# A change to a kernel

A Trainium2 kernel in Tile for eight cores. Each change is traced through the code before it is run; then its result is given, and at the end why.

## The inputs

From the reference program:

~~~python
D_MODEL = 1024
BATCH = 1
SEQ = 1024
DEPTH = 1
GRID_W = 64
CTX_LEN = 256
N_MOD = 6
EPS = 1e-6
NEG_INF = -1e30
HEAD_DIM = 64
NA_WIDTH = D_MODEL // 2
NA_HEADS = NA_WIDTH // HEAD_DIM
LRU_WIDTH = D_MODEL // 4
LRU_HEADS = 4
LRU_BLOCK = LRU_WIDTH // LRU_HEADS
SC_WIDTH = D_MODEL - NA_WIDTH - LRU_WIDTH
COL_Q = 0
COL_K = COL_Q + NA_WIDTH
COL_V = COL_K + NA_WIDTH
COL_RX = COL_V + NA_WIDTH
COL_RG = COL_RX + LRU_WIDTH
COL_SB = COL_RG + LRU_WIDTH
COL_SC = COL_SB + SC_WIDTH
COL_SX = COL_SC + SC_WIDTH
IN_WIDTH = COL_SX + SC_WIDTH
LRU_CONV = 4
LRU_CONV_LEFT = 2
RG_C = 8.0
SC_CONV = 3
SC_CONV_LEFT = 1
WIN_R = 8
WIN_C = 16
Q_COLS = 16
K_COLS = 32
N_EXPERTS = 16
N_GROUPS = 4
E_PER_GROUP = N_EXPERTS // N_GROUPS
TOP_K = 2
D_EXPERT = 512
kernel_name = 'hybrid_na_rglru_shortconv_moe_dit'
~~~

The reference program's inputs, by name, type and shape, before any split over the cores:

~~~text
x: bfloat16 [1, 1024, 1024]
c: bfloat16 [1, 1024]
ctx: bfloat16 [1, 256, 1024]
c_ctx: bfloat16 [1024]
w_ada: bfloat16 [1, 1024, 6144]
b_ada: bfloat16 [1, 6144]
norm_mix_g: bfloat16 [1, 1024]
w_in: bfloat16 [1, 1024, 2816]
lru_conv_w: bfloat16 [1, 4, 256]
lru_conv_b: bfloat16 [1, 256]
rg_w: bfloat16 [1, 2, 2, 4, 64, 64]
rg_b: bfloat16 [1, 2, 2, 256]
rg_lam: bfloat16 [1, 2, 256]
na_rpb: bfloat16 [1, 8, 15, 31]
sc_conv_w: bfloat16 [1, 3, 256]
sc_conv_b: bfloat16 [1, 256]
mix_out_g: bfloat16 [1, 1024]
w_out: bfloat16 [1, 1024, 1024]
norm_ffn_g: bfloat16 [1, 1024]
w_router: bfloat16 [1024, 16]
b_router: bfloat16 [16]
w_gate: bfloat16 [1, 16, 1024, 512]
w_up: bfloat16 [1, 16, 1024, 512]
w_down: bfloat16 [1, 16, 512, 1024]
final_g: bfloat16 [1024]
~~~

## The kernel

This version passes the check below. Parts that the changes do not touch are left out, as marked.

~~~python
import numpy as np
import ml_dtypes
import concourse.bass as bass
from concourse import mybir
from concourse.libnrt import PhysicalAddress, get_dma_mask_from_physical, logical_to_physical_core_id
A = mybir.AluOpType
F = mybir.ActivationFunctionType
X = mybir.AxisListType.X
bf = mybir.dt.bfloat16
f32 = mybir.dt.float32
f32r = mybir.dt.float32r
ALL = ("core_a", "core_b", "hbm")
G8 = [list(range(8))]
CAP = 40
ROUNDS = ((40, 16), (56, 40), (96, 40))
NEG = -1e30
NARM = 512
DBG = False
def input_shard_spec():
    return {
        "x": (None, ALL, None),
        "ctx": (None, ALL, None),
# ... lines 23 to 39 left out
COLCLS = [0, 1, 1, 2]
def _consts():
# ... lines 42 to 48 left out
    iota = np.tile(np.arange(1, CAP + 1), (128, 1))
# ... lines 50 to 60 left out
    for rh in range(2):
        for cb in (0, 1, 3):
            m = np.full((8, 16, 12, 32), NEG)
            for r_ in range(8):
                row = rh * 8 + 7 - r_
                r0 = min(max(row - 4, 0), 8)
                for c_ in range(16):
                    col = cb * 16 + 15 - c_
                    c0 = min(max(col - 8, 0), 48)
                    for j in range(12):
                        kr = rh * 4 + j
                        if r0 <= kr < r0 + 8:
                            lo = c0 - KC0[cb]
                            m[r_, c_, j, lo : lo + 16] = 0
            masks[:, rh * 3 + COLCLS[cb], :] = m.reshape(128, 384)
    return pack, b16(sel), b16(masks)
def kernel(tc, ins, outs):
    nc = tc.nc
    V, S, P, T, Y = nc.vector, nc.scalar, nc.gpsimd, nc.tensor, nc.sync
# ... lines 80 to 84 left out
    def dbg(name, ap, shape, dt):
        if DBG:
            d = nc.dram_tensor(name, list(shape), dt)
            Y.dma_start(out=d[:], in_=ap)
    with tc.sbuf_pool(name="per", bufs=1) as per, tc.psum_pool(name="ps", bufs=2) as ps:
        def mm():
            return ps.tile([128, 512], f32, tag="mm", name="mm")
        def big():
            return ps.tile([128, 1024], f32, tag="s", name="s")
        def tt():
            return ps.tile([128, 1024], bf, tag="t", name="t")
        def tf():
            return ps.tile([128, 512], f32, tag="t", name="tf")
        x_sb = per.tile([128, 1024], bf, name="x_sb")
        idt = per.tile([128, 128], bf, name="idt")
        pack = per.tile([128, pack_np.shape[1] - 128], bf, name="pack")
        wo = per.tile([128, 8, 1024], bf, name="wo")
        wg = per.tile([128, 2, 8, 512], bf, name="wg")
        wu0 = per.tile([128, 8, 512], bf, name="wu0")
        g2b = per.tile([128, 1024], f32, name="g2b")
        af = per.tile([128, 8], f32, name="af")
        sf = per.tile([128, 8], f32, name="sf")
        g5b = per.tile([128, 1024], bf, name="g5b")
        vT = per.tile([128, 64], f32, name="vT")
        vT2 = per.tile([128, 16], f32, name="vT2")
        mhalf = per.tile([128, 1], f32, name="mhalf")
        wrA = per.tile([128, 8, 16], f32, name="wrA")
        cb16 = per.tile([128, 16], f32, name="cb16")
        yr = per.tile([128, 8, 128], f32, name="yr")
# ... lines 114 to 119 left out
        identf = per.tile([128, 128], f32, name="identf")
        with tc.sbuf_pool(name="ea", bufs=1) as ea:
            with tc.sbuf_pool(name="e0", bufs=1) as e0:
                ctx_sb = e0.tile([32, 1024], bf, name="ctx_sb")
                vr = e0.tile([64, 128], bf, name="vr")
                vr2 = e0.tile([16, 128], bf, name="vr2")
                wi_raw = e0.tile([128, 2816], bf, name="wi_raw")
                wa = e0.tile([128, 2048], bf, name="wa")
                wa2 = e0.tile([128, 4096], bf, name="wa2")
                sel = ea.tile([128, 64], bf, name="sel")
                V.memset(vr[:], 0.0)
                rs = ea.tile([128, 2], f32, name="rs")
                V.memset(rs[:], 0.0)
                vrb = ea.tile([16, 128], bf, name="vrb")
                V.memset(vr2[:], 0.0)
                rb = ea.tile([1, 832], bf, name="rb")
# ... lines 136 to 153 left out
                rb_d = nc.dram_tensor("rb_d", [832], bf)
                Y.dma_start(out=rb_d[:].unsqueeze(0), in_=rb[:])
                tb = ea.tile([128, 6, 384], bf, name="tb")
# ... lines 157 to 161 left out
                rgw = ea.tile([128, 2, 2, 32], bf, name="rgw")
# ... lines 163 to 165 left out
                ms = ea.tile([128, 2], f32, name="ms")
                junk = e0.tile([128, 1024], bf, name="junk")
# ... lines 168 to 179 left out
                for h in range(2):
                    xs_ = e0.tile([128, 4, 160], bf, name=f"xs{h}")
# ... lines 182 to 184 left out
                    xT.append(ea.tile([128, 8, 640], bf, name=f"xr{h}"))
                def xk(k):
                    return xT[k // 4][:, :, (k % 4) * 160 : (k % 4) * 160 + 160]
                pv = tt()
                T.transpose(pv[:, 0:64], vr[:], ident[0:64, 0:64])
                V.tensor_copy(vT[:], pv[:, 0:64])
                th = ea.tile([128, 2], f32, name="th")
                condf = ea.tile([128, 2], f32, name="condf")
                cond = ea.tile([128, 2, 2], bf, name="cond")
# ... lines 194 to 201 left out
                msend = ea.tile([128, 32], f32, name="msend")
# ... lines 203 to 206 left out
                v2 = ea.tile([128, 16], f32, name="v2")
                V.tensor_copy(v2[:], pv[:, 0:16])
                V.tensor_copy(vT2[:], pv[:, 16:32])
                hb = ea.tile([64, 2], f32, name="hb")
                V.tensor_scalar(out=hb[:], in0=v2[0:64, 5:7], scalar1=0.5, scalar2=None, op0=A.mult)
                sp = ea.tile([64, 4], f32, name="sp")
# ... lines 213 to 218 left out
                sp4 = ea.tile([64, 1], f32, name="sp4")
                V.tensor_scalar(out=sp4[:], in0=sp[:, 3:4], scalar1=-4.0, scalar2=None, op0=A.mult)
                ws = e0.tile([128, 8, 384], bf, name="ws")
# ... lines 222 to 229 left out
                wr = e0.tile([128, 8, 384], bf, name="wr")
                mr = ea.tile([128, 8, 32], f32, name="mr")
                rsg = ea.tile([128, 8, 2], f32, name="rsg")
                with tc.collective(replica_groups=G8, shared_outs=[xT[0][:], xT[1][:], wr[:], mr[:], rsg[:]], sems=5) as cc:
                    AG = "R p f -> S p R f"
# ... lines 235 to 238 left out
                    i4 = cc.remote_dma_broadcast_einops(xT[1][:], xs[1][:].rearrange("p k t -> p (k t)"), remote_sem=cc.sems[4], repeat=AG)
                    cc.wait_inc(cc.sems[0], i0, acquire=[xT[0][:]])
                    cc.wait_inc(cc.sems[1], i1, acquire=[rsg[:]])
                    cc.wait_inc(cc.sems[2], i2, acquire=[mr[:]])
                    cc.wait_inc(cc.sems[3], i3, acquire=[wr[:]])
                    cc.wait_inc(cc.sems[4], i4, acquire=[xT[1][:]])
                rsr = ea.tile([128, 8, 160], f32, name="rsr")
                prs = [tf(), tf()]
# ... lines 247 to 251 left out
                m48 = ea.tile([128, 2, 48], f32, name="m48")
                mred = ea.tile([128, 32], f32, name="mred")
# ... lines 254 to 260 left out
                am = ea.tile([128, 2, 8], f32, name="am")
                shb = ea.tile([128, 2, 8, 2], bf, name="shb")
                V.scalar_tensor_tensor(out=am[:], in0=m48[:, :, 8:16], scalar=1.0, in1=vT[:, 56:64].unsqueeze(1).to_broadcast([128, 2, 8]), op0=A.add, op1=A.mult)
                V.tensor_copy(shb[:, :, :, 0], m48[:, :, 0:8])
                V.tensor_tensor(out=shb[:, :, :, 1], in0=m48[:, :, 0:8], in1=shb[:, :, :, 0], op=A.subtract)
                def gate(ap):
                    V.tensor_scalar(out=ap, in0=am[0 : ap.shape[0], 0, 0:1], scalar1=0.0, scalar2=None, op0=A.mult)
                mk = ea.tile([128, 6, 384], bf, name="mk")
# ... lines 269 to 285 left out
                wl = ea.tile([128, 2, 8, 384], bf, name="wl")
                wc = ea.tile([128, 2, 8, 256], bf, name="wc")
# ... lines 288 to 296 left out
            with tc.sbuf_pool(name="e1", bufs=1, reuse_waits="tile") as e1, tc.sbuf_pool(name="wk", bufs=2, reuse_waits="tile") as wk:
                Qhh = e1.tile([128, 8, 128], bf, name="Qhh")
                Qlo = e1.tile([128, 8, 128], bf, name="Qlo")
                Kst = e1.tile([128, 1280], bf, name="Kst")
                KW = e1.tile([128, 4, 16, 32], bf, name="KW")
                VW = e1.tile([64, 4, 16, 32], f32, name="VW")
                VTc = e1.tile([64, 256], f32, name="VTc")
                ones = e1.tile([128, 128], bf, name="ones")
                VO = e1.tile([128, 18, 128], f32, name="VO")
                P.memset(ones[:], 1.0)
                P.memset(VO[:, :, 64:128], 1.0)
                RXs = e1.tile([128, 1027], bf, name="RXs")
                RXc = e1.tile([128, 259], bf, name="RXc")
                gel = e1.tile([32, 1024], f32, name="gel")
                sb_ = e1.tile([32, 1024], f32, name="sb_")
                CX = e1.tile([32, 1026], f32, name="CX")
                ysend = e1.tile([128, 1024], f32, name="ysend")
                for t_, a, b in ((RXs, 0, 2), (RXs, 1026, 1027), (RXc, 0, 2), (RXc, 258, 259), (CX, 0, 1), (CX, 1025, 1026)):
                    P.memset(t_[:, a:b], 0.0)
                def proj(out, w, c0, c1, rhs):
                    for z in range(2):
                        for k in range(8):
                            T.matmul(out, lhsT=w[:, z, k, c0:c1], rhs=rhs(k), start=z == 0 and k == 0, stop=z == 1 and k == 7)
                def split(dst, src, bias):
                    S.activation(dst[64:128], src, F.Identity, bias=bias)
                    V.scalar_tensor_tensor(out=dst[0:64], in0=src, scalar=bias, in1=dst[64:128], op0=A.add, op1=A.subtract)
                def ksplit(t0, n, ut, bias):
                    S.activation(Kst[0:64, t0 : t0 + n], ut[0:64, 0:n], F.Identity, bias=bias)
                    V.scalar_tensor_tensor(out=Kst[64:128, t0 : t0 + n], in0=ut[0:64, 0:n], scalar=bias, in1=Kst[0:64, t0 : t0 + n], op0=A.add, op1=A.subtract)
                rsc = rsr[:, :, 128:160]
                def lat_mm(i, h):
                    pu = mm()
                    proj(pu[:], wl, i * 128, i * 128 + 128, lambda k: xk(k)[:, h * 4 : h * 4 + 4, 0:128])
                    return pu
                def lat(i, pus=None):
                    for h in range(2):
                        t0 = h * 512
                        pu = pus[h] if pus else lat_mm(i, h)
                        ut = wk.tile([128, 512], f32, name="ut")
# ... lines 336 to 375 left out
                msend2 = ea.tile([128, 32], f32, name="msend2")
                V.tensor_reduce(out=msend2[:], in_=pm[:, 0:64].rearrange("p (m a) -> p m a", a=2), axis=X, op=A.add)
                mr2 = ea.tile([128, 8, 32], f32, name="mr2")
                with tc.collective(replica_groups=G8, shared_outs=[mr2[:]], sems=1) as cc:
                    (recv,) = cc.sems
                    inc = cc.remote_dma_broadcast_einops(mr2[:], msend2[:], remote_sem=recv, repeat="R p f -> S p R f")
                    cc.wait_inc(recv, inc, acquire=[mr2[:]])
                bu = ea.tile([128, 5], f32, name="bu")
                bu2 = ea.tile([128, 5], f32, name="bu2")
# ... lines 385 to 390 left out
                ut = wk.tile([128, 512], f32, name="ut")
                V.tensor_tensor(out=ut[64:128, 0:256].rearrange("p (r t) -> p r t", t=32), in0=pu[64:128, 0:256].rearrange("p (r t) -> p r t", t=32), in1=rsc[64:128], op=A.mult)
                split(RXc[:, 2:258], ut[64:128, 0:256], bu[64:128, 4:5])
                diag = e1.tile([128, 4, 128], bf, name="diag")
                for k in range(4):
                    P.tensor_scalar(out=diag[:, k, :], in0=addi, scalar1=v2[:, k : k + 1], scalar2=None, op0=A.mult)
                rx = e1.tile([128, 1280], bf, name="rx")
# ... lines 398 to 403 left out
                bb = e1.tile([64, 1280], f32, name="bb")
                ti = e1.tile([64, 1280], f32, name="ti")
                tr = e1.tile([64, 1280], f32, name="tr")
                sq = e1.tile([64, 1280], f32, name="sq")
# ... lines 408 to 433 left out
                ut = wk.tile([128, 512], f32, name="ut")
# ... lines 435 to 450 left out
                def scores(i):
# ... lines 452 to 459 left out
                    nm = wk.tile([128, 1], f32, name="nm")
                    V.tensor_reduce(out=nm[:], in_=s[:, 256:896], axis=X, op=A.max, negate=True)
                    dg = wk.tile([128, 128], bf, name="dg")
                    V.tensor_scalar(out=dg[:], in0=ident, scalar1=nm[:], scalar2=None, op0=A.mult)
                    return dg
                def attend(i, dg, yp):
# ... lines 466 to 475 left out
                    pT = wk.tile([128, 640], f32, name="pT")
# ... lines 477 to 481 left out
                for i in range(8):
                    if i % 4 == 0:
                        yp = mm()
                    if i < 7:
                        dgs.append(scores(i + 1))
                    attend(i, dgs[i], yp)
                    rh, cb = i // 4, i % 4
                    y_ = yp[:, cb * 128 : cb * 128 + 128]
                    rc = wk.tile([64, 128], f32, name="rc")
                    V.reciprocal(rc[:], y_[64:128, :])
                    V.tensor_tensor(
                        out=ysend[0:64, rh * 512 : rh * 512 + 512].rearrange("p (r b c) -> p b r c", r=8, b=4)[:, cb],
                        in0=y_[0:64, ::-1].rearrange("p (r c) -> p r c", c=16),
                        in1=rc[:, ::-1].rearrange("p (r c) -> p r c", c=16),
# ... lines 496 to 499 left out
                hr = bb[0:32, 0:1024]
                S.copy(hr, hh[32:64, 256:1280][:, ::-1])
                P.tensor_tensor(out=hr, in0=hr, in1=hh[0:32, 256:1280], op=A.add)
                V.tensor_tensor(out=ysend[64:96, :], in0=hr, in1=gel[:], op=A.mult)
                sc = e1.tile([32, 1024], f32, name="sc")
                V.tensor_scalar(out=sc[:], in0=CX[:, 0:1024], scalar1=v2[0:32, 8:9], scalar2=v2[0:32, 11:12], op0=A.mult, op1=A.add)
                for k in (1, 2):
                    V.scalar_tensor_tensor(out=sc[:], in0=CX[:, k : k + 1024], scalar=v2[0:32, 8 + k : 9 + k], in1=sc[:], op0=A.mult, op1=A.add)
                V.tensor_tensor(out=ysend[96:128, :], in0=sc[:], in1=sb_[:], op=A.mult)
                dbg("d_ysend", ysend[:], [128, 1024], f32)
                with tc.collective(replica_groups=G8, shared_outs=[yr[:]], sems=1) as cc:
                    (recv,) = cc.sems
                    inc = cc.remote_dma_broadcast_einops(yr[:], ysend[:], remote_sem=recv, rearrange="R p (S f) -> S p R f")
                    cc.wait_inc(recv, inc, acquire=[yr[:]])
                mred2 = ea.tile([128, 32], f32, name="mred2")
                V.tensor_reduce(out=mred2[:], in_=mr2[:].rearrange("p r c -> p c r"), axis=X, op=A.add)
                V.tensor_tensor(out=m48[:, 0, 16:48], in0=mred2[:], in1=vT[:, 24:56], op=A.add)
                m48b = ea.tile([128, 8], bf, name="m48b")
                V.tensor_copy(m48b[:], m48[:, 0, 40:48])
                V.tensor_copy(sf[:], m48[:, 0, 24:32])
                for ci, dst in enumerate((g2b, g5b)):
                    pr = big()
                    for k in range(8):
                        if ci == 0:
                            T.matmul(pr[:, k * 128 : k * 128 + 128], lhsT=m48[:, 0, 16 + k : 17 + k].to_broadcast([128, 128]), rhs=identf[:], start=True, stop=True)
                        else:
                            T.matmul(pr[:, k * 128 : k * 128 + 128], lhsT=m48b[:, k : k + 1].to_broadcast([128, 128]), rhs=ident, start=True, stop=True)
                    for h in range(2):
                        S.copy(dst[:, h * 512 : h * 512 + 512], pr[:, h * 512 : h * 512 + 512])
            V.tensor_copy(wo[:, 0, 0:1], bu[:, 0:1])
            V.tensor_copy(wu0[:, 0, 0:1], bu[:, 0:1])
            for j in range(2):
                V.tensor_copy(wg[:, j, 0, 0:1], bu[:, 0:1])
            for (a, n, lo) in ((0, 64, 0), (64, 32, 512), (96, 32, 768)):
                Y.dma_start(out=wo[a : a + n], in_=ins["w_out"][0, lo : lo + 8 * n].rearrange("(r p) d -> p r d", p=n))
            for j in range(2):
                Y.dma_start(out=wg[:, j], in_=ins["w_gate"][0, j].rearrange("(k p) n -> p k n", p=128))
                if j == 0:
                    Y.dma_start(out=wu0[:], in_=ins["w_up"][0, 0].rearrange("(k p) n -> p k n", p=128))
            wrb = ea.tile([128, 8, 16], bf, name="wrb")
            wrf = ea.tile([128, 8, 16], f32, name="wrf")
            Y.dma_start(out=wrb[:], in_=ins["w_router"][:].rearrange("(k p) e -> p k e", p=128))
            P.tensor_copy(wrf[:], wrb[:])
            V.scalar_tensor_tensor(out=af[:], in0=m48[:, 0, 32:40], scalar=1.0, in1=vT2[:, 0:8], op0=A.add, op1=A.mult)
            P.tensor_tensor(out=wrA[:], in0=wrf[:], in1=af[:].unsqueeze(2).to_broadcast([128, 8, 16]), op=A.mult)
            brt = ea.tile([1, 16], bf, name="brt")
            Y.dma_start(out=brt[:], in_=ins["b_router"][:].unsqueeze(0))
            pcr = mm()
            for k in range(8):
                T.matmul(pcr[0:1, 0:16], lhsT=m48[:, 0, 24 + k : 25 + k], rhs=wrf[:, k, :], start=k == 0, stop=k == 7)
            crow = ea.tile([1, 16], f32, name="crow")
            V.tensor_tensor(out=crow[:], in0=pcr[0:1, 0:16], in1=brt[:], op=A.add)
            onesf = ea.tile([1, 128], f32, name="onesf")
            V.memset(onesf[:], 1.0)
            pcr2 = mm()
            T.matmul(pcr2[:, 0:16], lhsT=onesf[:], rhs=crow[:], start=True, stop=True)
            V.tensor_copy(cb16[:], pcr2[:, 0:16])
        with tc.sbuf_pool(name="la", bufs=1, reuse_waits="tile") as la, tc.sbuf_pool(name="lw", bufs=2, reuse_waits="tile") as lw:
            wd = la.tile([128, 8, 1024], bf, name="wd")
            wu1 = la.tile([128, 8, 512], bf, name="wu1")
            fgb = la.tile([128, 1024], bf, name="fgb")
            for ap in (wu1[:, 0, 0:1], wd[:, 0, 0:1], wd[:, 4, 0:1], fgb[:, 0:1]):
                V.tensor_scalar(out=ap, in0=yr[:, 0, 0:1], scalar1=0.0, scalar2=None, op0=A.mult)
            Y.dma_start(out=wu1[:], in_=ins["w_up"][0, 1].rearrange("(k p) n -> p k n", p=128))
            for j in range(2):
                Y.dma_start(out=wd[:, 4 * j : 4 * j + 4], in_=ins["w_down"][0, j].rearrange("(k p) n -> p k n", p=128))
            Y.dma_start(out=fgb[:], in_=ins["final_g"][:].partition_broadcast(128))
            y2 = la.tile([128, 8, 128], f32r, name="y2")
            grpf = la.tile([128, 128], f32r, name="grpf")
            P.tensor_copy(grpf[:], grp)
            S.activation(y2[:, 0:4], yr[:, 0:4], F.Square)
            V.tensor_tensor(out=y2[:, 4:8], in0=yr[:, 4:8], in1=yr[:, 4:8], op=A.mult)
            pg = mm()
            for r in range(8):
                T.matmul(pg[:, 0:128], lhsT=grpf[:], rhs=y2[:, r, :], start=r == 0, stop=r == 7)
            rg = la.tile([128, 128], f32, name="rg")
            V.tensor_scalar(out=rg[:], in0=pg[:, 0:128], scalar1=1e-6, scalar2=None, op0=A.add)
            S.activation(rg[:], rg[:], F.Sqrt)
            warm = la.tile([128, 1], f32, name="warm")
            S.activation(warm[:], rg[:, 0:1], F.Exp, scale=0.0)
            V.reciprocal(rg[:], rg[:])
            yh = la.tile([128, 2, 8, 128], bf, name="yh")
            yf = la.tile([128, 8, 128], f32, name="yf")
            for r in range(8):
                V.scalar_tensor_tensor(out=yf[:, r, :], in0=yr[:, r, :], scalar=vT2[:, 8 + r : 9 + r], in1=rg[:], op0=A.mult, op1=A.mult)
                S.copy(yh[:, 0, r, :], yf[:, r, :])
                V.tensor_tensor(out=yh[:, 1, r, :], in0=yf[:, r, :], in1=yh[:, 0, r, :], op=A.subtract)
            x1 = la.tile([128, 1024], f32, name="x1")
            st = la.tile([128, 12], f32, name="st")
            jk = la.tile([128, 1024], bf, name="jk")
            x1T = la.tile([128, 1024], f32, name="x1T")
            pieces = ((0, 512), (512, 256), (768, 256))
            for i, (o, w_) in enumerate(pieces):
                o_ = slice(o, o + w_)
                po = mm()
                for r in range(8):
                    for z in range(2):
                        T.matmul(po[:, 0:w_], lhsT=yh[:, z, r, :], rhs=wo[:, r, o_], start=z == 0 and r == 0, stop=z == 1 and r == 7)
                V.tensor_tensor(out=x1[:, o_], in0=po[:, 0:w_], in1=g2b[:, o_], op=A.mult)
                V.tensor_tensor(out=x1[:, o_], in0=x1[:, o_], in1=x_sb[:, o_], op=A.add)
                S.activation(jk[:, o_], x1[:, o_], F.Square, accum_out=st[:, 8 + i : 9 + i])
                px = tf()
                for k in range(w_ // 128):
                    T.transpose(px[:, k * 128 : k * 128 + 128], x1[:, o + k * 128 : o + k * 128 + 128], identf[:])
                (V.tensor_copy if i == 2 else S.copy)(x1T[:, o_], px[:, 0:w_])
            dbg("d_x1", x1[:], [128, 1024], f32)
            V.tensor_reduce(out=st[:, 0:1], in_=st[:, 8:11], axis=X, op=A.add)
            V.tensor_scalar(out=st[:, 1:2], in0=st[:, 0:1], scalar1=1 / 1024, scalar2=1e-6, op0=A.mult, op1=A.add)
            P.tensor_tensor(out=st[:, 1:2], in0=st[:, 1:2], in1=mhalf[:], op=A.pow)
            pl = big()
            for k in range(8):
                T.matmul(pl[:, 0:16], lhsT=x1T[:, k * 128 : k * 128 + 128], rhs=wrA[:, k, :], start=k == 0, stop=k == 7)
            lg = la.tile([128, 4, 4], f32, name="lg")
            lgv = lg[:].rearrange("p a b -> p (a b)")
            V.scalar_tensor_tensor(out=lgv, in0=pl[:, 0:16], scalar=st[:, 1:2], in1=cb16[:], op0=A.mult, op1=A.add)
            h2 = la.tile([128, 1024], bf, name="h2")
            P.tensor_scalar(out=h2[:], in0=x1[:], scalar1=st[:, 1:2], scalar2=None, op0=A.mult)
            dbg("d_lg", lgv, [128, 16], f32)
            V.tensor_reduce(out=st[:, 2:3], in_=lgv, axis=X, op=A.max, negate=True)
            ex = la.tile([128, 4, 4], f32, name="ex")
            S.activation(ex[:].rearrange("p a b -> p (a b)"), lgv, F.Exp, bias=st[:, 2:3])
            m1 = la.tile([128, 4], f32, name="m1")
            m2 = la.tile([128, 4], f32, name="m2")
            e2 = la.tile([128, 4, 4], f32, name="e2")
            es = la.tile([128, 4, 4], f32, name="es")
            gs = la.tile([128, 4], f32, name="gs")
            sl = la.tile([128, 4, 4], f32, name="sl")
            wt = la.tile([128, 4, 4], f32, name="wt")
            V.tensor_reduce(out=m1[:], in_=lg[:], axis=X, op=A.max)
            V.tensor_tensor(out=e2[:], in0=lg[:], in1=m1[:].unsqueeze(2).to_broadcast([128, 4, 4]), op=A.is_equal)
            V.scalar_tensor_tensor(out=e2[:], in0=e2[:], scalar=NEG, in1=lg[:], op0=A.mult, op1=A.add)
            V.tensor_reduce(out=m2[:], in_=e2[:], axis=X, op=A.max)
            V.tensor_tensor(out=sl[:], in0=lg[:], in1=m2[:].unsqueeze(2).to_broadcast([128, 4, 4]), op=A.is_ge)
            V.tensor_tensor(out=es[:], in0=ex[:], in1=sl[:], op=A.mult)
            V.tensor_reduce(out=gs[:], in_=es[:], axis=X, op=A.add)
            V.tensor_reduce(out=st[:, 3:4], in_=gs[:], axis=X, op=A.max)
            V.tensor_scalar(out=gs[:], in0=gs[:], scalar1=st[:, 3:4], scalar2=None, op0=A.is_ge)
            slb = la.tile([128, 16], bf, name="slb")
            slb3 = slb[:].rearrange("p (a b) -> p a b", a=4)
            V.tensor_tensor(out=slb3, in0=sl[:], in1=gs[:].unsqueeze(2).to_broadcast([128, 4, 4]), op=A.mult)
            pp_ = mm()
            T.matmul(pp_[:, 0:16], lhsT=upper, rhs=slb[:], start=True, stop=True)
            p1 = la.tile([128, 16], bf, name="p1")
            V.scalar_tensor_tensor(out=p1[:], in0=pp_[:, 0:16], scalar=1.0, in1=slb[:], op0=A.add, op1=A.mult)
            def dispatch(pb, n):
                D = []
                for h in range(2):
                    D_ = la.tile([128, 8, n], bf, name=f"D{h}")
                    V.tensor_tensor(
                        out=D_[:],
                        in0=iota[:, 0:n].unsqueeze(1).to_broadcast([128, 8, n]),
                        in1=pb[:, h * 8 : h * 8 + 8].unsqueeze(2).to_broadcast([128, 8, n]),
                        op=A.is_equal,
                    )
                    D.append(D_)
                return D
# ... lines 656 to 659 left out
            onesb = la.tile([128, 128], bf, name="onesb")
# ... lines 661 to 663 left out
            cm = la.tile([128, 1], f32, name="cm")
            V.tensor_reduce(out=cm[:], in_=pcn[:, 0:16], axis=X, op=A.max)
            cmr = la.tile([128, 8], f32, name="cmr")
            cmi = la.tile([128, 1], mybir.dt.int32, name="cmi")
            def moe_send(base, n, with_counts):
                if base:
                    pb1 = la.tile([128, 16], bf, name="pb1")
                    V.tensor_scalar(out=pb1[:], in0=p1[:], scalar1=-float(base), scalar2=None, op0=A.add)
                    D = dispatch(pb1, n)
                else:
                    D = D_first
                xg = []
                for hf in range(2):
                    xd = la.tile([128, 8, 4, 2 * n], bf, name=f"xd{hf}")
                    for d4 in range(4):
                        dt_ = hf * 4 + d4
                        pd = (mm(), big())
                        for h in range(2):
                            T.matmul(pd[h][:, 0 : 8 * n], lhsT=h2[:, dt_ * 128 : dt_ * 128 + 128], rhs=D[h][:], start=True, stop=True)
                        for h in range(2):
                            src = pd[h][:, 0 : 8 * n].rearrange("p (s f) -> p s f", s=4)
                            dst = xd[:, h * 4 : h * 4 + 4, d4, :]
                            if h == 0:
                                V.tensor_scalar(out=dst, in0=src, scalar1=af[:, dt_ : dt_ + 1], scalar2=sf[:, dt_ : dt_ + 1], op0=A.mult, op1=A.add)
                            else:
                                S.activation(dst, src, F.Identity, bias=sf[:, dt_ : dt_ + 1], scale=af[:, dt_ : dt_ + 1])
                    xg_ = la.tile([128, 8, 8 * n], bf, name=f"xg{hf}")
                    outs_ = [xg_[:]] + ([cmr[:]] if with_counts and hf == 0 else [])
                    with tc.collective(replica_groups=G8, shared_outs=outs_, sems=len(outs_)) as cc:
                        inc = cc.remote_dma_broadcast_einops(xg_[:], xd[:].rearrange("p s d f -> p s (d f)"), remote_sem=cc.sems[0], rearrange="R p S f -> S p R f")
                        if len(outs_) > 1:
                            inc2 = cc.remote_dma_broadcast_einops(cmr[:].unsqueeze(2), cm[:], remote_sem=cc.sems[1], repeat="R p f -> S p R f")
                        cc.wait_inc(cc.sems[0], inc, acquire=[xg_[:]])
                        if len(outs_) > 1:
                            cc.wait_inc(cc.sems[1], inc2, acquire=[cmr[:]])
                    xg.append(xg_)
                return xg, D
            def moe_weights(n, D, wt_, x=""):
                tiles = [(o, min(16, n - o)) for o in range(0, n, 16)]
                nt = len(tiles)
                Wt = la.tile([128, 2 * nt, 128], bf, name=f"Wt{x}")
                for j in range(2):
                    pw = tt()
                    Dw = la.tile([128, 8 * n], bf, name=f"Dw{j}")
                    for (o, z) in tiles:
                        for h in range(2):
                            P.tensor_tensor(
# ... lines 711 to 714 left out
                            )
                    for t, (o, z) in enumerate(tiles):
                        T.transpose(pw[0 : 8 * z, t * 128 : t * 128 + 128], Dw[:, 8 * o : 8 * o + 8 * z], ident)
                        V.tensor_copy(Wt[0 : 8 * z, j * nt + t, :], pw[0 : 8 * z, t * 128 : t * 128 + 128])
                return Wt, tiles
            def moe_expert(j, n, xg, tiles, x=""):
                nt = len(tiles)
                hid = la.tile([128, 4, 8 * n], bf, name=f"hid{j}")
                for m in range(4):
                    pgu = big()
                    for w_, o in ((wg[:, j], 0), ((wu0, wu1)[j], 512)):
                        for k in range(8):
                            d0 = (k % 4) * 2 * n + j * n
                            T.matmul(pgu[:, o : o + 8 * n], lhsT=w_[:, k, m * 128 : m * 128 + 128], rhs=xg[k // 4][:, :, d0 : d0 + n], start=k == 0, stop=k == 7)
                    sg = lw.tile([128, 8 * n], bf, name="sg")
                    S.activation(sg[:], pgu[:, 0 : 8 * n], F.Silu)
                    for (o, z) in tiles:
                        V.tensor_tensor(
                            out=hid[:, m, 8 * o : 8 * o + 8 * z].rearrange("p (r s) -> p r s", r=8),
                            in0=sg[:].rearrange("p (r s) -> p r s", r=8)[:, :, o : o + z],
                            in1=pgu[:, 512 : 512 + 8 * n].rearrange("p (r s) -> p r s", r=8)[:, :, o : o + z],
                            op=A.mult,
                        )
                ye = la.tile([128, nt, 1024], bf, name=f"ye{j}")
                for t, (o, z) in enumerate(tiles):
                    for h in range(2):
                        pq = mm()
                        for m in range(4):
                            T.matmul(pq[0 : 8 * z, :], lhsT=hid[:, m, 8 * o : 8 * o + 8 * z], rhs=wd[:, j * 4 + m, h * 512 : h * 512 + 512], start=m == 0, stop=m == 3)
                        V.tensor_tensor(out=ye[0 : 8 * z, t, h * 512 : h * 512 + 512], in0=pq[0 : 8 * z, :], in1=g5b[0 : 8 * z, h * 512 : h * 512 + 512], op=A.mult)
                yg_ = la.tile([128, nt, 1024], bf, name=f"yg{j}{x}")
                nf = n // 16
                with tc.collective(replica_groups=G8, shared_outs=[yg_[:]], sems=1) as cc:
                    (recv,) = cc.sems
                    inc = cc.remote_dma_broadcast_einops(
                        yg_[:, 0:nf].rearrange("p t d -> p (t d)"), ye[:, 0:nf].rearrange("p t d -> p (t d)"), remote_sem=recv, rearrange="R (S a) f -> S (R a) f"
                    )
                    if n % 16:
                        q = 8 * (n % 16)
                        inc = inc + cc.remote_dma_broadcast_einops(yg_[0:q, nf], ye[0:q, nf], remote_sem=recv, rearrange="R (S a) f -> S (R a) f")
                    cc.wait_inc(recv, inc, acquire=[yg_[:]])
                return yg_
            def moe_combine(j, yg, Wt, tiles):
                nt = len(tiles)
                pf = big()
                for h in range(2):
                    for t in range(nt):
                        q = 8 * tiles[t][1]
                        T.matmul(pf[:, h * 512 : h * 512 + 512], lhsT=Wt[0:q, j * nt + t, :], rhs=yg[0:q, t, h * 512 : h * 512 + 512], start=t == 0, stop=t == nt - 1)
                return pf
            def add(pf):
                for h in range(2):
                    V.tensor_tensor(out=x1[:, h * 512 : h * 512 + 512], in0=pf[:, h * 512 : h * 512 + 512], in1=x1[:, h * 512 : h * 512 + 512], op=A.add)
            def moe_extra(rounds):
                base, n = rounds[0]
                xg, D = moe_send(base, n, False)
                Wx, tx = moe_weights(n, D, wtv, "x")
                for j in range(2):
                    add(moe_combine(j, moe_expert(j, n, xg, tx, "x"), Wx, tx))
                if rounds[1:]:
                    with tc.If(peak > rounds[1][0]):
                        moe_extra(rounds[1:])
            wtv = wt[:].rearrange("p a b -> p (a b)")
            xg, D = moe_send(0, CAP, True)
            wt2 = la.tile([128, 16], f32, name="wt2")
            one = la.tile([128, 1], f32, name="one")
            V.tensor_reduce(out=cmi[:], in_=cmr[:], axis=X, op=A.max)
            V.tensor_scalar(out=one[:], in0=cmr[:, 0:1], scalar1=0.0, scalar2=1.0, op0=A.mult, op1=A.add)
            V.tensor_scalar(out=wt2[:], in0=wtv, scalar1=one[:], scalar2=None, op0=A.mult)
            tiles = [(o, min(16, CAP - o)) for o in range(0, CAP, 16)]
            yg0 = moe_expert(0, CAP, xg, tiles)
            Wt, tiles = moe_weights(CAP, D, wt2[:])
            yg1 = moe_expert(1, CAP, xg, tiles)
            add(moe_combine(0, yg0, Wt, tiles))
            peak = nc.values_load(cmi[0:1, 0:1], min_val=0, max_val=128, skip_runtime_bounds_check_because="a count of 128 tokens")
            def finish():
                pf = moe_combine(1, yg1, Wt, tiles)
                st2 = la.tile([128, 4], f32, name="st2")
                x2 = la.tile([128, 1024], f32, name="x2")
                for h in range(2):
                    o_ = slice(h * 512, h * 512 + 512)
                    V.tensor_tensor(out=x2[:, o_], in0=pf[:, o_], in1=x1[:, o_], op=A.add)
                    S.activation(jk[:, o_], x2[:, o_], F.Square, accum_out=st2[:, h : h + 1])
                    (P, V)[h].tensor_tensor(out=x1[:, o_], in0=x2[:, o_], in1=fgb[:, o_], op=A.mult)
                V.tensor_tensor(out=st2[:, 2:3], in0=st2[:, 0:1], in1=st2[:, 1:2], op=A.add)
                V.tensor_scalar(out=st2[:, 2:3], in0=st2[:, 2:3], scalar1=1 / 1024, scalar2=1e-6, op0=A.mult, op1=A.add)
                P.tensor_tensor(out=st2[:, 2:3], in0=st2[:, 2:3], in1=mhalf[:], op=A.pow)
                ob = [la.tile([128, 256], bf, name=f"ob{q}") for q in range(4)]
                for q in range(4):
                    o_ = slice(q * 256, q * 256 + 256)
                    if q % 2 == 0:
                        V.tensor_scalar(out=ob[q][:], in0=x1[:, o_], scalar1=st2[:, 2:3], scalar2=None, op0=A.mult)
                    else:
                        S.activation(ob[q][:], x1[:, o_], F.Copy, scale=st2[:, 2:3])
                oe = [la.tile([128, 7, 256], bf, name=f"oe{q}") for q in range(4)]
                rows = outs[0][0].rearrange("(r p) d -> p r d", p=128)
                with tc.collective(replica_groups=G8, shared_outs=[t[:] for t in oe], sems=4) as cc:
                    for arm in tc.SwitchCoreId([mybir.EngineType.Pool, mybir.EngineType.SP], n=NARM):
                        rank = arm.logical % 8
                        root = logical_to_physical_core_id(arm.logical - rank, arm.node_id_4)
                        dst = PhysicalAddress.from_phys(root, node_id=arm.node_id_4)
                        mask = lambda core: get_dma_mask_from_physical(core, root)
                        if rank:
                            for q in range(4):
                                cc.remote_dma(oe[q][:, rank - 1, :], ob[q][:], remote_sem=cc.sems[q], pid=dst.pnc, routing_id=dst.rid, dma_engine_mask=mask(arm.pa.phys))
                        else:
                            chip = [logical_to_physical_core_id(arm.logical + r, arm.node_id_4) for r in range(1, 8)]
                            cc.wait_entry_barrier(synchronizes=[oe[0][:]])
                            for q in range(4):
                                Y.dma_start(out=rows[:, 0, q * 256 : q * 256 + 256], in_=ob[q][:])
                            for q in range(4):
                                cc.wait_inc(cc.sems[q], sum(mask(c).bit_count() for c in chip), acquire=[oe[q][:]])
                                Y.dma_start(out=rows[:, 1:8, q * 256 : q * 256 + 256], in_=oe[q][:])
            with tc.If(peak > CAP, preferred_fallthrough_block=False) as branch:
# ... lines 829 to 833 left out
~~~

## The check

Each version is built for the chip and then run in the instruction-level simulator with its race detector on. The run must end, and the outputs must be finite and agree with the reference within bounds. A version can fail by a data race, a semaphore race, a deadlock, NaN or inf, wrong values, a read of memory that it has not written, or a refusal by the build. The simulator fills memory that was never written with NaN and refuses most reads of bytes that still belong to an earlier tile. Tile gives a tile its slot at its first write; tiles of one tag take their slots in the order in which the code first writes them, while other ready work may be reordered; a deadlock over slots is found when the kernel is built.

## Change 1, to the kernel above

~~~diff
--- before.py
+++ after.py
@@ -95,6 +95,10 @@
             return ps.tile([128, 1024], bf, tag="t", name="t")
         def tf():
             return ps.tile([128, 512], f32, tag="t", name="tf")
+        def keep_clock(lhsT, n):
+            pk = mm()
+            for _ in range(n):
+                T.matmul(pk[0:16, :], lhsT=lhsT, rhs=x_sb[:, 0:512], start=True, stop=True)
         x_sb = per.tile([128, 1024], bf, name="x_sb")
         idt = per.tile([128, 128], bf, name="idt")
         pack = per.tile([128, pack_np.shape[1] - 128], bf, name="pack")
@@ -511,6 +515,9 @@
                     (recv,) = cc.sems
                     inc = cc.remote_dma_broadcast_einops(yr[:], ysend[:], remote_sem=recv, rearrange="R p (S f) -> S p R f")
                     cc.wait_inc(recv, inc, acquire=[yr[:]])
+                wb1 = ea.tile([128, 16], bf, name="wb1")
+                P.tensor_copy(wb1[:], ysend[:, 0:16])
+                keep_clock(wb1[:], 8)
                 mred2 = ea.tile([128, 32], f32, name="mred2")
                 V.tensor_reduce(out=mred2[:], in_=mr2[:].rearrange("p r c -> p c r"), axis=X, op=A.add)
                 V.tensor_tensor(out=m48[:, 0, 16:48], in0=mred2[:], in1=vT[:, 24:56], op=A.add)
@@ -572,16 +579,19 @@
             pg = mm()
             for r in range(8):
                 T.matmul(pg[:, 0:128], lhsT=grpf[:], rhs=y2[:, r, :], start=r == 0, stop=r == 7)
-            rg = la.tile([128, 128], f32, name="rg")
-            V.tensor_scalar(out=rg[:], in0=pg[:, 0:128], scalar1=1e-6, scalar2=None, op0=A.add)
-            S.activation(rg[:], rg[:], F.Sqrt)
-            warm = la.tile([128, 1], f32, name="warm")
-            S.activation(warm[:], rg[:, 0:1], F.Exp, scale=0.0)
-            V.reciprocal(rg[:], rg[:])
+            rg = la.tile([128, 3, 128], f32, name="rg")
+            V.tensor_scalar(out=rg[:, 0], in0=pg[:, 0:128], scalar1=1e-6, scalar2=None, op0=A.add)
+            S.activation(rg[:, 1], rg[:, 0], F.Sqrt)
+            V.reciprocal(rg[:, 2], rg[:, 1])
+            warm = la.tile([128, 16], bf, name="warm")
+            S.activation(warm[:], rg[:, 0, 0:16], F.Exp, scale=0.0)
+            wb2 = la.tile([128, 16], bf, name="wb2")
+            P.tensor_copy(wb2[:], rg[:, 0, 0:16])
+            keep_clock(wb2[:], 7)
             yh = la.tile([128, 2, 8, 128], bf, name="yh")
             yf = la.tile([128, 8, 128], f32, name="yf")
             for r in range(8):
-                V.scalar_tensor_tensor(out=yf[:, r, :], in0=yr[:, r, :], scalar=vT2[:, 8 + r : 9 + r], in1=rg[:], op0=A.mult, op1=A.mult)
+                V.scalar_tensor_tensor(out=yf[:, r, :], in0=yr[:, r, :], scalar=vT2[:, 8 + r : 9 + r], in1=rg[:, 2], op0=A.mult, op1=A.mult)
                 S.copy(yh[:, 0, r, :], yf[:, r, :])
                 V.tensor_tensor(out=yh[:, 1, r, :], in0=yf[:, r, :], in1=yh[:, 0, r, :], op=A.subtract)
             x1 = la.tile([128, 1024], f32, name="x1")
@@ -601,7 +611,7 @@
                 px = tf()
                 for k in range(w_ // 128):
                     T.transpose(px[:, k * 128 : k * 128 + 128], x1[:, o + k * 128 : o + k * 128 + 128], identf[:])
-                (V.tensor_copy if i == 2 else S.copy)(x1T[:, o_], px[:, 0:w_])
+                S.copy(x1T[:, o_], px[:, 0:w_])
             dbg("d_x1", x1[:], [128, 1024], f32)
             V.tensor_reduce(out=st[:, 0:1], in_=st[:, 8:11], axis=X, op=A.add)
             V.tensor_scalar(out=st[:, 1:2], in0=st[:, 0:1], scalar1=1 / 1024, scalar2=1e-6, op0=A.mult, op1=A.add)
@@ -609,6 +619,9 @@
             pl = big()
             for k in range(8):
                 T.matmul(pl[:, 0:16], lhsT=x1T[:, k * 128 : k * 128 + 128], rhs=wrA[:, k, :], start=k == 0, stop=k == 7)
+            wb3 = la.tile([128, 16], bf, name="wb3")
+            S.copy(wb3[:], x1T[:, 1008:1024])
+            keep_clock(wb3[:], 7)
             lg = la.tile([128, 4, 4], f32, name="lg")
             lgv = lg[:].rearrange("p a b -> p (a b)")
             V.scalar_tensor_tensor(out=lgv, in0=pl[:, 0:16], scalar=st[:, 1:2], in1=cb16[:], op0=A.mult, op1=A.add)
@@ -720,12 +733,7 @@
             def moe_expert(j, n, xg, tiles, x=""):
                 nt = len(tiles)
                 hid = la.tile([128, 4, 8 * n], bf, name=f"hid{j}")
-                for m in range(4):
-                    pgu = big()
-                    for w_, o in ((wg[:, j], 0), ((wu0, wu1)[j], 512)):
-                        for k in range(8):
-                            d0 = (k % 4) * 2 * n + j * n
-                            T.matmul(pgu[:, o : o + 8 * n], lhsT=w_[:, k, m * 128 : m * 128 + 128], rhs=xg[k // 4][:, :, d0 : d0 + n], start=k == 0, stop=k == 7)
+                def hidden(m, pgu):
                     sg = lw.tile([128, 8 * n], bf, name="sg")
                     S.activation(sg[:], pgu[:, 0 : 8 * n], F.Silu)
                     for (o, z) in tiles:
@@ -735,6 +743,16 @@
                             in1=pgu[:, 512 : 512 + 8 * n].rearrange("p (r s) -> p r s", r=8)[:, :, o : o + z],
                             op=A.mult,
                         )
+                for mp in ((0, 1), (2, 3)):
+                    pgus = [big() for m in mp]
+                    for kh in range(2):
+                        for m, pgu in zip(mp, pgus):
+                            for w_, o in ((wg[:, j], 0), ((wu0, wu1)[j], 512)):
+                                for k in range(4 * kh, 4 * kh + 4):
+                                    d0 = (k % 4) * 2 * n + j * n
+                                    T.matmul(pgu[:, o : o + 8 * n], lhsT=w_[:, k, m * 128 : m * 128 + 128], rhs=xg[kh][:, :, d0 : d0 + n], start=k == 0, stop=k == 7)
+                    for m, pgu in zip(mp, pgus):
+                        hidden(m, pgu)
                 ye = la.tile([128, nt, 1024], bf, name=f"ye{j}")
                 for t, (o, z) in enumerate(tiles):
                     for h in range(2):
@@ -742,29 +760,33 @@
                         for m in range(4):
                             T.matmul(pq[0 : 8 * z, :], lhsT=hid[:, m, 8 * o : 8 * o + 8 * z], rhs=wd[:, j * 4 + m, h * 512 : h * 512 + 512], start=m == 0, stop=m == 3)
                         V.tensor_tensor(out=ye[0 : 8 * z, t, h * 512 : h * 512 + 512], in0=pq[0 : 8 * z, :], in1=g5b[0 : 8 * z, h * 512 : h * 512 + 512], op=A.mult)
-                yg_ = la.tile([128, nt, 1024], bf, name=f"yg{j}{x}")
                 nf = n // 16
-                with tc.collective(replica_groups=G8, shared_outs=[yg_[:]], sems=1) as cc:
-                    (recv,) = cc.sems
-                    inc = cc.remote_dma_broadcast_einops(
-                        yg_[:, 0:nf].rearrange("p t d -> p (t d)"), ye[:, 0:nf].rearrange("p t d -> p (t d)"), remote_sem=recv, rearrange="R (S a) f -> S (R a) f"
-                    )
-                    if n % 16:
-                        q = 8 * (n % 16)
-                        inc = inc + cc.remote_dma_broadcast_einops(yg_[0:q, nf], ye[0:q, nf], remote_sem=recv, rearrange="R (S a) f -> S (R a) f")
-                    cc.wait_inc(recv, inc, acquire=[yg_[:]])
-                return yg_
+                q = 8 * (n % 16)
+                yg_ = [la.tile([128, nf, 1024], bf, name=f"yg{j}{x}")]
+                if q:
+                    yg_.append(la.tile([q, 1, 1024], bf, name=f"yt{j}{x}"))
+                with tc.collective(replica_groups=G8, shared_outs=[t[:] for t in yg_], sems=len(yg_)) as cc:
+                    inc = [
+                        cc.remote_dma_broadcast_einops(
+                            yg_[0][:].rearrange("p t d -> p (t d)"), ye[:, 0:nf].rearrange("p t d -> p (t d)"), remote_sem=cc.sems[0], rearrange="R (S a) f -> S (R a) f"
+                        )
+                    ]
+                    if q:
+                        inc.append(cc.remote_dma_broadcast_einops(yg_[1][:, 0], ye[0:q, nf], remote_sem=cc.sems[1], rearrange="R (S a) f -> S (R a) f"))
+                    for c_, t in enumerate(yg_):
+                        cc.wait_inc(cc.sems[c_], inc[c_], acquire=[t[:]])
+                return [yg_[0][:, t] for t in range(nf)] + ([yg_[1][:, 0]] if q else [])
             def moe_combine(j, yg, Wt, tiles):
                 nt = len(tiles)
-                pf = big()
-                for h in range(2):
-                    for t in range(nt):
-                        q = 8 * tiles[t][1]
-                        T.matmul(pf[:, h * 512 : h * 512 + 512], lhsT=Wt[0:q, j * nt + t, :], rhs=yg[0:q, t, h * 512 : h * 512 + 512], start=t == 0, stop=t == nt - 1)
+                pf = [mm(), mm()]
+                for t in range(nt):
+                    q = 8 * tiles[t][1]
+                    for h in range(2):
+                        T.matmul(pf[h][:], lhsT=Wt[0:q, j * nt + t, :], rhs=yg[t][0:q, h * 512 : h * 512 + 512], start=t == 0, stop=t == nt - 1)
                 return pf
             def add(pf):
                 for h in range(2):
-                    V.tensor_tensor(out=x1[:, h * 512 : h * 512 + 512], in0=pf[:, h * 512 : h * 512 + 512], in1=x1[:, h * 512 : h * 512 + 512], op=A.add)
+                    V.tensor_tensor(out=x1[:, h * 512 : h * 512 + 512], in0=pf[h][:], in1=x1[:, h * 512 : h * 512 + 512], op=A.add)
             def moe_extra(rounds):
                 base, n = rounds[0]
                 xg, D = moe_send(base, n, False)
@@ -789,14 +811,14 @@
             peak = nc.values_load(cmi[0:1, 0:1], min_val=0, max_val=128, skip_runtime_bounds_check_because="a count of 128 tokens")
             def finish():
                 pf = moe_combine(1, yg1, Wt, tiles)
-                st2 = la.tile([128, 4], f32, name="st2")
+                st2 = la.tile([128, 8], f32, name="st2")
                 x2 = la.tile([128, 1024], f32, name="x2")
-                for h in range(2):
-                    o_ = slice(h * 512, h * 512 + 512)
-                    V.tensor_tensor(out=x2[:, o_], in0=pf[:, o_], in1=x1[:, o_], op=A.add)
-                    S.activation(jk[:, o_], x2[:, o_], F.Square, accum_out=st2[:, h : h + 1])
-                    (P, V)[h].tensor_tensor(out=x1[:, o_], in0=x2[:, o_], in1=fgb[:, o_], op=A.mult)
-                V.tensor_tensor(out=st2[:, 2:3], in0=st2[:, 0:1], in1=st2[:, 1:2], op=A.add)
+                for i, (o, w_) in enumerate(pieces):
+                    o_ = slice(o, o + w_)
+                    V.tensor_tensor(out=x2[:, o_], in0=pf[o // 512][:, o % 512 : o % 512 + w_], in1=x1[:, o_], op=A.add)
+                    S.activation(jk[:, o_], x2[:, o_], F.Square, accum_out=st2[:, 4 + i : 5 + i])
+                    (P, V, V)[i].tensor_tensor(out=x1[:, o_], in0=x2[:, o_], in1=fgb[:, o_], op=A.mult)
+                V.tensor_reduce(out=st2[:, 2:3], in_=st2[:, 4:7], axis=X, op=A.add)
                 V.tensor_scalar(out=st2[:, 2:3], in0=st2[:, 2:3], scalar1=1 / 1024, scalar2=1e-6, op0=A.mult, op1=A.add)
                 P.tensor_tensor(out=st2[:, 2:3], in0=st2[:, 2:3], in1=mhalf[:], op=A.pow)
                 ob = [la.tile([128, 256], bf, name=f"ob{q}") for q in range(4)]
~~~

### Trace

1. The hunks, in order.
 - `keep_clock`: new helper, one `mm()` tile (tag "mm", one bank), `n` matmuls into `pk[0:16, :]`, rhs `x_sb[:, 0:512]`.
 - `wb1` in `ea`: a Pool copy of `ysend[:, 0:16]`, then 8 matmuls.
 - `rg` becomes [128, 3, 128]; `warm` becomes [128, 16] bf16; `wb2` plus 7 matmuls; the `yf` loop reads `rg[:, 2]`.
 - The third `x1T` copy moves to Scalar.
 - `wb3` from `x1T[:, 1008:1024]` plus 7 matmuls.
 - `moe_expert`: two `big()` tiles open together, k split in halves.
 - `yg_` becomes a list: [128, nf, 1024] and [q, 1, 1024], one semaphore each.
 - `moe_combine`: two `mm()` tiles in place of one `big()`; `add` follows.
 - `finish`: three pieces, `st2` [128, 8], a reduce over columns 4:7.

2. `keep_clock` operands. lhsT is [128, 16] bf16 and rhs [128, 512] bf16, so the output is 16 partitions by 512 fp32 = 2048 bytes, exactly one bank, as the Trainium skill's PSUM page limits a matmul. Each has `start=True, stop=True`, so nothing stale is added. Eight writes go to one bank from TensorE only; that page says matmuls start and complete in program order, and there is one tile position. No bank conflict follows.

3. Does a tile without a reader hold its slot? The release depends on all accessors, here the matmuls alone. At the first call the two tiles ahead under "mm" are `yp` tiles, whose readers (`V.reciprocal(rc[:], y_[64:128, :])` and the `ysend` write) stand earlier. At the second call, the order is pcr, pcr2, pg, pk, po: pk takes the slot of pcr2, read by `V.tensor_copy(cb16[:], pcr2[:, 0:16])`; the first po takes that of pg, read by the `rg[:, 0]` write. At the third, pk follows three po tiles, each read by the `x1` multiply. All those readers precede in code and wait for nothing behind pk.

4. Who writes the sources? `ysend` 0:64 comes from the attention loop, whose write begins in printed lines and runs into omitted ones; 64:96 and 96:128 have printed writes across 0:1024. The first 16 columns belong to rh=0, cb=0, written at i=0. The Pool copy and the outgoing broadcast both read `ysend`, and no later line writes it. `x_sb` lives in `per`, is loaded in omitted lines, and is also read at the `x1` residual. `x1T[:, 1008:1024]` is inside piece (768, 256), written by `S.copy`. Pool touches only SBUF here.

5. `rg`. Plane 0 is `pg` plus 1e-6, plane 1 its Sqrt, plane 2 the reciprocal; the `yf` loop takes plane 2. `warm` reads plane 0 with `scale=0.0`: 0 times a finite value, exp gives 1. `wb2` copies `rg[:, 0, 0:16]`, which exists by then. The former in-place chain is gone, so the dropped overwrite waits are no longer needed. Plane 0 is never rewritten.

6. Could the two open `big()` tiles deadlock? Tag "s" has two slots of two banks; with "mm" 2 banks and "t" 2 banks the total is 8. For pair (0, 1) both slots must be free of `pl` and of the `pd` tiles of `moe_send`; those readers (the `lgv` line and `S.activation(dst, src, F.Identity, ...)`) need neither pgu. First writes come as pgu0, pgu1. Pair (2, 3): pgu2 needs `hidden(0)` done, pgu3 `hidden(1)`; both stand earlier. `hidden` takes `sg` from two slots, each freed by its multiplies. For j=1 the same holds after m=3 of j=0.

7. Are interleaved accumulation groups safe? One pgu holds o=0 and o=512, that is byte offsets 0 and 2048, separate banks; the two pgus are separate slots. So four groups occupy four banks, and a `first_mm` clears only its own bank. By hand for n=40, j=1: kh=0, k=0: start, d0=40, `xg[0][:, :, 40:80]`; k=3: d0=280, 280:320; kh=1, k=4: d0=40 on `xg[1]`, no start; k=7: d0=280, stop. Same pairs as `xg[k // 4]` before. Output 320 columns fits a bank.

8. The split `yg_`. n=40: nf=2, q=64, tiles (0,16), (16,16), (32,8). Tile 0 is [128, 2, 1024], sent from `ye[:, 0:2]`; tile 1 is [64, 1, 1024], sent from `ye[0:64, 2]`, with S=8 and a=8. `ye` rows 0:64 of t=2 are written with 8*z=64. `sems=2`; `inc[0]` meets only `cc.sems[0]`, `inc[1]` only `cc.sems[1]`, and each wait acquires its own tile. Could a reader see the tail early? It is acquired on the second semaphore alone, which only the second transfer raises. For n=16: nf=1, q=0, one tile and one semaphore. In the extra rounds `yg0x` has 1 then 2 planes under one tag, sized to the maximum.

9. Space. Old `yg`: 3*2048 = 6144 bytes; new 4096 + 2048 = 6144. `rg` grows 1024, and the rest is tens of bytes. The printed `per` tiles add to about 55 KB and `la` with `lw` to about 143 KB, some 198 KB of about 208 KiB; the omitted constants are small beside the rest. The `ea` growth is 32 bytes.

10. `moe_combine`. List entries are views: `yg_[0][:, 0]`, `yg_[0][:, 1]`, `yg_[1][:, 0]`, the last [64, 1024]. t=0 starts, t=2 stops with q=64, lhsT `Wt[0:64, j*3+2, :]`. Both `pf` banks run t-outer; separate banks, so separate clears. Two open "mm" tiles: the `pq` tiles ahead are read by the `ye` multiply, and the first `pf` pair by `add`. In `finish` the second pair follows that `add`. The branch lines around `finish` are left out; `finish` itself opens and drains its pair.

11. `finish` indices. (0,512): `pf[0][:, 0:512]`; (512,256): `pf[1][:, 0:256]`; (768,256): `pf[1][:, 256:512]`. Accumulators go to columns 4, 5, 6, the reduce reads 4:7. `x1` is overwritten after `x2` read the same piece, an ordering Tile tracks. Only one PSUM input per Vector instruction; Pool's multiply uses SBUF.

12. Weighing. No step left a fault. The riskiest new access is the read of the 64-row tail through its own semaphore, closed by `cc.wait_inc(cc.sems[c_], inc[c_], acquire=[t[:]])`; next is the pair of open `big()` tiles, closed by the order of `hidden`. The forecast is a pass, with some doubt left for omitted lines and builder behaviour on the narrower shared tile.

Verdict before the run: it passes the check (chance of passing: 85 in 100).

### Result

The version passed the check.

## Why change 1 passed

A near version read memory that it had not written, or went out of bounds:

~~~text
concourse.bass_interp.WorkerFailure: Worker process crashed during simulation: 1 (exit code 1), 2 (exit code 1), 3 (exit code 1), 4 (exit code 1), 6 (exit code 1), 7 (exit code 1), 8 (exit code 1)
Worker 1 raised RuntimeError: Attempt to read data for sbuf tensor wo_105 (id: 9) accessed memory that's uninitialized
(The other workers' errors are in this exception's `raised`, and on stderr.)
~~~

From that version to this one:

~~~diff
--- before.py
+++ after.py
@@ -99,5 +99,5 @@
             pk = mm()
             for _ in range(n):
-                T.matmul(pk[0:16, :], lhsT=lhsT, rhs=wo[:, 0, 0:512], start=True, stop=True)
+                T.matmul(pk[0:16, :], lhsT=lhsT, rhs=x_sb[:, 0:512], start=True, stop=True)
         x_sb = per.tile([128, 1024], bf, name="x_sb")
         idt = per.tile([128, 128], bf, name="idt")
~~~

The easiest place to break was the right operand of the filler matmuls. `keep_clock(wb1[:], 8)` is first called beside the `yr` exchange, while `wo` is not yet loaded. The near version read `wo[:, 0, 0:512]` there. The printed writers of `wo`, `V.tensor_copy(wo[:, 0, 0:1], bu[:, 0:1])` and the three `Y.dma_start(out=wo[a : a + n], ...)`, stand after that call. Tile tracks dependencies in code order, so the early matmuls wait for no load and the later writes wait for them. The message fits: `wo_105` "accessed memory that's uninitialized"; that the first call made the read is likely, since the message names no instruction. The other two calls follow the loads.

This version reads `rhs=x_sb[:, 0:512]`. Its load lies in left-out lines; the passing run shows those bytes written before the first call. The stationary operands have earlier writers too: `P.tensor_copy(wb1[:], ysend[:, 0:16])`, the `wb2` copy of `rg[:, 0, 0:16]` and the `wb3` copy of `x1T`.

The rule comes from the check's message and from Tile's ordering by code: a read gets only what an earlier line wrote. The split tail is also closed, by `cc.wait_inc(cc.sems[c_], inc[c_], acquire=[t[:]])`: the tile's later reads wait for its own count.

On a chip. No chip run of this version is shown, and a pass in the simulator leaves that open.

The trace in hindsight. Step 4 decided it: it asked who writes each source and named `x_sb` as loaded and read elsewhere, though it did not set the early call against the load of other weights.

Step 9 is false: "`la` with `lw` to about 143 KB" and "some 198 KB". The printed tiles add to 144,172 bytes, with `per` at 55,828 a total of 200,000; still below about 212,800.

Step 3's "the two tiles ahead under "mm" are `yp` tiles" and step 4's load of `x_sb` rested on left-out lines. The result shows for this build that the slots did not deadlock, that `x_sb` was written in time and that the builder accepts the narrower shared tile; it does not show which tiles stood ahead under "mm".

To carry over. When filler matmuls are called early from a shared helper, check at the first call, in code order, that every operand's bytes already have a writer, even where later calls come after the load.
